# Re-timing of the per-part operand building, combining, storing and residual save in the convolution FFN's parts loop

A Trainium2 kernel in Tile, reviewed for correctness before it was run.

## The reference

~~~python
import math
import jax, jax.numpy as jnp
from jax import lax
import numpy as np
D_MODEL = 1024
BATCH = 1
SEQ = 256
DEPTH = 2
DEC_BATCH = 1
DEC_SEQ = 512
PAST_LEN = 128
M_HEADS = 4
M_QK_DIM = 256
M_V_DIM = 256
M_CHUNK = 128
M_IN = 2 * M_HEADS * M_QK_DIM + 2 * M_HEADS * M_V_DIM + 4 * M_HEADS
A_HEADS = 16
A_KV_HEADS = 4
A_GROUP = A_HEADS // A_KV_HEADS
A_HEAD_DIM = 64
WINDOW = 128
A_BLOCK = 128
A_SPAN = A_BLOCK + 2 * WINDOW
A_IN = A_HEADS * A_HEAD_DIM + 2 * A_KV_HEADS * A_HEAD_DIM
NUM_BUCKETS = 32
MAX_DISTANCE = 128
D_FF = 2816
CONV_WIDTH = 3
EPS = 1e-6
N_MIXERS = 2
N_MLSTM_LAYERS = (DEPTH + 1) // 2
N_ATTN_LAYERS = DEPTH // 2
kernel_name = 'hybrid_mlstm_swa_convffn_encoder'
def rmsnorm(x, g):
    xf = x.astype(jnp.float32)
    y = xf * lax.rsqrt(jnp.mean(xf * xf, axis=-1, keepdims=True) + EPS)
    return (y * g.astype(jnp.float32)).astype(x.dtype)
def mlstm_scan(q, k, v, ig, lf):
    B, H, S, DK = q.shape
    DV = v.shape[-1]
    nc = S // M_CHUNK
    chunk = lambda t: jnp.moveaxis(t.reshape(B, H, nc, M_CHUNK, *t.shape[3:]), 2, 0)
    xs = (chunk(q), chunk(k), chunk(v), chunk(ig), chunk(lf))
    tril = jnp.tril(jnp.ones((M_CHUNK, M_CHUNK), dtype=bool))
    def step(carry, inp):
        C, n, m = carry
        qc, kc, vc, igc, lfc = inp
        b = jnp.cumsum(lfc, axis=-1)
        log_d = b[..., :, None] - b[..., None, :] + igc[..., None, :]
        log_d = jnp.where(tril, log_d, -jnp.inf)
        m_inter = b + m[..., None]
        m_t = jnp.maximum(jnp.max(log_d, axis=-1), m_inter)
        s = jnp.einsum('bhtd,bhsd->bhts', qc, kc) * jnp.exp(log_d - m_t[..., None])
        w_inter = jnp.exp(m_inter - m_t)[..., None]
        num = jnp.einsum('bhts,bhse->bhte', s, vc) + w_inter * jnp.einsum('bhtd,bhde->bhte', qc, C)
        den = jnp.sum(s, axis=-1, keepdims=True) + w_inter * jnp.einsum('bhtd,bhd->bht', qc, n)[..., None]
        h = num / jnp.maximum(jnp.abs(den), jnp.exp(-m_t)[..., None])
        b_last = b[..., -1]
        log_w = b_last[..., None] - b + igc
        m_new = jnp.maximum(b_last + m, jnp.max(log_w, axis=-1))
        decay = jnp.exp(b_last + m - m_new)
        w = jnp.exp(log_w - m_new[..., None])
        C_new = decay[..., None, None] * C + jnp.einsum('bhs,bhsd,bhse->bhde', w, kc, vc)
        n_new = decay[..., None] * n + jnp.einsum('bhs,bhsd->bhd', w, kc)
        return (C_new, n_new, m_new), h
    init = (jnp.zeros((B, H, DK, DV), jnp.float32), jnp.zeros((B, H, DK), jnp.float32),
            jnp.zeros((B, H), jnp.float32))
    _, hs = lax.scan(step, init, xs)
    return jnp.moveaxis(hs, 0, 2).reshape(B, H, S, DV)
def mlstm_mixer(h, w_in, b_gate, head_g, w_out):
    B, S, _ = h.shape
    qk = M_HEADS * M_QK_DIM
    vw = M_HEADS * M_V_DIM
    proj = h @ w_in
    q = proj[..., :qk]
    k = proj[..., qk:2 * qk]
    v = proj[..., 2 * qk:2 * qk + vw]
    o = proj[..., 2 * qk + vw:2 * qk + 2 * vw]
    gates = (proj[..., 2 * qk + 2 * vw:] + b_gate).astype(jnp.float32).reshape(B, S, 2, 2, M_HEADS)
    gates = jnp.transpose(gates, (2, 3, 0, 4, 1))
    heads = lambda t, d: jnp.transpose(t.reshape(B, S, M_HEADS, d), (0, 2, 1, 3)).astype(jnp.float32)
    qh = heads(q, M_QK_DIM) * (M_QK_DIM ** -0.5)
    kh = heads(k, M_QK_DIM)
    vh = heads(v, M_V_DIM)
    h_fwd = mlstm_scan(qh, kh, vh, gates[0, 0], jax.nn.log_sigmoid(gates[0, 1]))
    rev = lambda t: jnp.flip(t, axis=2)
    h_bwd = rev(mlstm_scan(rev(qh), rev(kh), rev(vh), rev(gates[1, 0]),
                           rev(jax.nn.log_sigmoid(gates[1, 1]))))
    hs = h_fwd + h_bwd
    hs = hs * lax.rsqrt(jnp.mean(hs * hs, axis=-1, keepdims=True) + EPS) * head_g.astype(jnp.float32)[None, :, None, :]
    hs = jnp.transpose(hs, (0, 2, 1, 3)).reshape(B, S, vw).astype(h.dtype)
    return (hs * jax.nn.sigmoid(o)) @ w_out
def t5_bucket(rel):
    nb = NUM_BUCKETS // 2
    max_exact = nb // 2
    ret = jnp.where(rel > 0, nb, 0)
    n = jnp.abs(rel)
    nf = jnp.maximum(n, 1).astype(jnp.float32)
    large = max_exact + (jnp.log(nf / max_exact) / math.log(MAX_DISTANCE / max_exact)
                         * (nb - max_exact)).astype(jnp.int32)
    large = jnp.minimum(large, nb - 1)
    return ret + jnp.where(n < max_exact, n, large)
def swa_mixer(h, w_in, sink, rel_bias, w_out):
    B, S, _ = h.shape
    qw = A_HEADS * A_HEAD_DIM
    kw = A_KV_HEADS * A_HEAD_DIM
    proj = h @ w_in
    q = proj[..., :qw].reshape(B, S, A_KV_HEADS, A_GROUP, A_HEAD_DIM)
    k = proj[..., qw:qw + kw].reshape(B, S, A_KV_HEADS, A_HEAD_DIM)
    v = proj[..., qw + kw:].reshape(B, S, A_KV_HEADS, A_HEAD_DIM)
    k_pad = jnp.pad(k, ((0, 0), (WINDOW, WINDOW), (0, 0), (0, 0)))
    v_pad = jnp.pad(v, ((0, 0), (WINDOW, WINDOW), (0, 0), (0, 0)))
    a_idx = jnp.arange(A_BLOCK)[:, None]
    c_idx = jnp.arange(A_SPAN)[None, :]
    rel = c_idx - WINDOW - a_idx
    band = jnp.abs(rel) <= WINDOW
    bias = jnp.transpose(rel_bias.astype(jnp.float32)[t5_bucket(rel)], (2, 0, 1))
    bias = bias.reshape(A_KV_HEADS, A_GROUP, A_BLOCK, A_SPAN)
    sink_l = sink.astype(jnp.float32).reshape(1, A_KV_HEADS, A_GROUP, 1, 1)
    scale = A_HEAD_DIM ** -0.5
    def block(i):
        qb = lax.dynamic_slice_in_dim(q, i * A_BLOCK, A_BLOCK, axis=1)
        kb = lax.dynamic_slice_in_dim(k_pad, i * A_BLOCK, A_SPAN, axis=1)
        vb = lax.dynamic_slice_in_dim(v_pad, i * A_BLOCK, A_SPAN, axis=1)
        s = jnp.einsum('bqkgd,bckd->bkgqc', qb, kb).astype(jnp.float32) * scale + bias
        key_pos = i * A_BLOCK - WINDOW + jnp.arange(A_SPAN)
        valid = band & ((key_pos >= 0) & (key_pos < S))[None, :]
        s = jnp.where(valid, s, -jnp.inf)
        m = jnp.maximum(jnp.max(s, axis=-1, keepdims=True), sink_l)
        p = jnp.exp(s - m)
        denom = jnp.sum(p, axis=-1, keepdims=True) + jnp.exp(sink_l - m)
        ob = jnp.einsum('bkgqc,bckd->bqkgd', p / denom, vb.astype(jnp.float32))
        return ob.astype(h.dtype)
    outs = lax.map(block, jnp.arange(S // A_BLOCK))
    outs = jnp.moveaxis(outs, 0, 1).reshape(B, S, qw)
    return outs @ w_out
def conv_ffn(h, w_up, conv_w, conv_b, w_down):
    u = h @ w_up
    u = lax.conv_general_dilated(u, conv_w[:, None, :], window_strides=(1,),
                                 padding=((CONV_WIDTH // 2, CONV_WIDTH // 2),),
                                 dimension_numbers=('NWC', 'WIO', 'NWC'),
                                 feature_group_count=2 * D_FF) + conv_b
    g = u[..., :D_FF]
    val = u[..., D_FF:]
    return (jax.nn.silu(g) * val) @ w_down
def trunk(x, c, adaln_w, adaln_b, norm_g, mlstm_w_in, mlstm_b_gate, mlstm_head_g, mlstm_w_out,
          attn_w_in, attn_sink, attn_w_out, rel_bias, ffn_w_up, ffn_conv_w, ffn_conv_b, ffn_w_down,
          final_g):
    for l in range(DEPTH):
        mod = jax.nn.silu(c) @ adaln_w[l] + adaln_b[l]
        sh1, sc1, g1, sh2, sc2, g2 = [t[:, None, :] for t in jnp.split(mod, 6, axis=-1)]
        h = rmsnorm(x, norm_g[l, 0]) * (1 + sc1) + sh1
        if l % N_MIXERS == 0:
            j = l // N_MIXERS
            y = mlstm_mixer(h, mlstm_w_in[j], mlstm_b_gate[j], mlstm_head_g[j], mlstm_w_out[j])
        else:
            j = l // N_MIXERS
            y = swa_mixer(h, attn_w_in[j], attn_sink[j], rel_bias, attn_w_out[j])
        x = x + g1 * y
        h = rmsnorm(x, norm_g[l, 1]) * (1 + sc2) + sh2
        x = x + g2 * conv_ffn(h, ffn_w_up[l], ffn_conv_w[l], ffn_conv_b[l], ffn_w_down[l])
    return rmsnorm(x, final_g)
def setup_inputs(seed: int = 0) -> dict:
    key = jax.random.key(seed)
    ks = jax.random.split(key, 24)
    nrm = lambda k, shape, s: jax.random.normal(k, shape, jnp.float32) * s
    d = D_MODEL
    ig_bias = nrm(ks[6], (N_MLSTM_LAYERS, 2, 1, M_HEADS), 0.1)
    f_bias = 3.0 + 3.0 * jax.random.uniform(ks[7], (N_MLSTM_LAYERS, 2, 1, M_HEADS), jnp.float32)
    b_gate = jnp.concatenate([ig_bias, f_bias], axis=2).reshape(N_MLSTM_LAYERS, 4 * M_HEADS)
    return {
        'x_prompt': nrm(ks[0], (BATCH, SEQ, d), 1.0),
        'x_sample': nrm(ks[1], (DEC_BATCH, DEC_SEQ, d), 1.0),
        'c_prompt': nrm(ks[2], (BATCH, d), 1.0),
        'c_sample': nrm(ks[3], (DEC_BATCH, d), 1.0),
        'adaln_w': nrm(ks[4], (DEPTH, d, 6 * d), 0.5 * d ** -0.5),
        'adaln_b': nrm(ks[5], (DEPTH, 6 * d), 0.02),
        'norm_g': 1.0 + nrm(ks[8], (DEPTH, 2, d), 0.05),
        'mlstm_w_in': nrm(ks[9], (N_MLSTM_LAYERS, d, M_IN), d ** -0.5),
        'mlstm_b_gate': b_gate,
        'mlstm_head_g': 1.0 + nrm(ks[10], (N_MLSTM_LAYERS, M_HEADS, M_V_DIM), 0.05),
        'mlstm_w_out': nrm(ks[11], (N_MLSTM_LAYERS, M_HEADS * M_V_DIM, d), (M_HEADS * M_V_DIM) ** -0.5),
        'attn_w_in': nrm(ks[12], (N_ATTN_LAYERS, d, A_IN), d ** -0.5),
        'attn_sink': nrm(ks[13], (N_ATTN_LAYERS, A_HEADS), 0.5),
        'attn_w_out': nrm(ks[14], (N_ATTN_LAYERS, A_HEADS * A_HEAD_DIM, d), (A_HEADS * A_HEAD_DIM) ** -0.5),
        'rel_bias': nrm(ks[15], (NUM_BUCKETS, A_HEADS), 0.5),
        'ffn_w_up': nrm(ks[16], (DEPTH, d, 2 * D_FF), d ** -0.5),
        'ffn_conv_w': nrm(ks[17], (DEPTH, CONV_WIDTH, 2 * D_FF), CONV_WIDTH ** -0.5),
        'ffn_conv_b': nrm(ks[18], (DEPTH, 2 * D_FF), 0.02),
        'ffn_w_down': nrm(ks[19], (DEPTH, D_FF, d), D_FF ** -0.5),
        'final_g': 1.0 + nrm(ks[20], (d,), 0.05),
    }
def reference(x_prompt, x_sample, c_prompt, c_sample, adaln_w, adaln_b, norm_g, mlstm_w_in,
              mlstm_b_gate, mlstm_head_g, mlstm_w_out, attn_w_in, attn_sink, attn_w_out, rel_bias,
              ffn_w_up, ffn_conv_w, ffn_conv_b, ffn_w_down, final_g):
    y_prompt = trunk(x_prompt, c_prompt, adaln_w, adaln_b, norm_g, mlstm_w_in, mlstm_b_gate,
                     mlstm_head_g, mlstm_w_out, attn_w_in, attn_sink, attn_w_out, rel_bias,
                     ffn_w_up, ffn_conv_w, ffn_conv_b, ffn_w_down, final_g)
    y_sample = trunk(x_sample, c_sample, adaln_w, adaln_b, norm_g, mlstm_w_in, mlstm_b_gate,
                     mlstm_head_g, mlstm_w_out, attn_w_in, attn_sink, attn_w_out, rel_bias,
                     ffn_w_up, ffn_conv_w, ffn_conv_b, ffn_w_down, final_g)
    return (y_prompt, y_sample)
_drawn_inputs = setup_inputs
def setup_inputs(seed=0):
    import zlib
    import numpy as np
    out = dict(_drawn_inputs(seed))
    spreads = {}
    factors = {'mlstm_head_g': 6.641, 'attn_sink': 40.988, 'rel_bias': 2.807, 'ffn_conv_b': 7.192}
    for name, (base, spread) in spreads.items():
        noise = np.random.default_rng([zlib.crc32(name.encode()), seed]).standard_normal(out[name].shape)
        drawn = base * np.exp(spread * noise) if base else spread * noise
        out[name] = __import__('jax').numpy.asarray(drawn.astype(out[name].dtype))
    for name, factor in factors.items():
        out[name] = (out[name] * factor).astype(out[name].dtype)
    return out
~~~

## The kernel before

This version passed the check below.

Parts that the change does not touch are left out, as marked.

~~~python
from contextlib import ExitStack, contextmanager, nullcontext
from itertools import chain
import numpy as np
import concourse.bacc as bacc
import concourse.bass as bass
import concourse.tile as tile
from concourse import mybir
from concourse.bass_utils import run_bass_kernel_spmd
F32 = mybir.dt.float32
R = mybir.dt.float32r
AF = mybir.ActivationFunctionType
ALU = mybir.AluOpType
P = 128
D = 1024
KC = D // P
T = 768
SEQS = ((256, 768), (0, 256))
SAMPLE, PROMPT = (256, 768, 0), (0, 256, 1)
RANGES = ((256, 512, 0), (512, 768, 0), PROMPT)
H = T // 2
HALVES = ((0, H, None), (H, T, None))
GAP = 4
TG = T + GAP
DEPTH = 2
FF = 2816
FC = FF // P
NPART = FC // 2
SOLO = 2
NBLK = 8
EPS = 1e-6
LAG = 3
GROUP = 3
AHEAD = 6
HELD = float("inf")
BIG = 1.0e30
WINDOW = 128
NG = 0
AB = NG + 32
CW = AB + 96
CB = CW + 264
HG = CB + 88
FG = HG + 8
SK = FG + 8
BG = SK + 16
CT = BG + 2
NCST = CT + 16
ID = 0
MF = ID + P
MB = MF + P
OH = MB + P
NKC = OH + 512
U_MIN = 0
U_MOUT = 16
U_AIN = 20
U_AOUT = 26
U_FFN = 30
N_UNITS = U_FFN + DEPTH * NPART * 3
PAIRED = (0, 4, 1, 5, 2, 6, 3, 7)
def col(t):
    return t + (GAP if t >= 256 else 0)
def pieces(c0, c1):
    return [(max(c0, s0), min(c1, s1), q) for q, (s0, s1) in enumerate(SEQS) if max(c0, s0) < min(c1, s1)]
class Norm:
# ... lines 64 to 96 left out
    def stages(self):
# ... lines 98 to 101 left out
        if pm is not None:
            self.begin(KC)
        else:
            pm = net.pa()
            for b in range(nb):
                for i, sq in enumerate(self.sums):
                    net.mm(pm[:, 2 * b : 2 * b + 2], sq[:, b * P : (b + 1) * P], net.inv, i == 0, i == len(self.sums) - 1)
        r = net.nt.tile([P, nb], F32, tag="nr", name=net.nm("nr"), bufs=3)
        mean = pm[:, : 2 * nb].rearrange("p (b s) -> p b s", s=2)[:, :, 0]
        if self.last:
            nc.scalar.activation(r, mean, AF.Copy, bias=EPS)
        else:
            nc.vector.tensor_scalar(r, mean, EPS, None, ALU.add)
        nc.gpsimd.tensor_tensor(r, r, net.mhalf[:, :nb], ALU.pow)
        yield 2.0
        pr = net.pa()[:, : self.n]
# ... lines 118 to 125 left out
class Net:
    def __init__(self, tc, ctx, io):
        self.tc, self.nc, self.io = tc, tc.nc, io
        pool = lambda n, **k: ctx.enter_context(tc.tile_pool(name=n, bufs=1, **k))
# ... lines 130 to 134 left out
        self.psp = pool("psum", space=bass.MemoryType.PSUM)
        self.dp = pool("scratch", space=bass.MemoryType.DRAM)
        self.turn = 0
        self.n = 0
# ... lines 139 to 141 left out
    def start(self, rng, gen):
        self.pend.append([next(gen), rng, gen])
    def tick(self, us):
        for p in list(self.pend):
            if p[0] is not HELD:
                p[0] -= us
            if p[0] <= 0:
                p[0] = next(p[2], None)
                if p[0] is None:
                    self.pend.remove(p)
    def advance(self, rng, until=None):
        for p in list(self.pend):
            while p[1] == rng and p[0] != until:
                p[0] = next(p[2], None)
                if p[0] is None:
                    self.pend.remove(p)
# ... lines 158 to 173 left out
    def banks(self, fixed):
        with self.tc.tile_pool(name="ps", bufs=1, space=bass.MemoryType.PSUM, reuse_waits="tile") as self.pb:
            self.bank = [self.pb.tile([P, 512], F32, name=self.nm("ps")) for _ in range(4)] if fixed else None
            yield
    def ps(self):
        if self.bank is None:
            return self.pb.tile([P, 512], F32, tag="ps", name=self.nm("ps"), bufs=4)
        self.turn += 1
        return self.bank[self.turn % 4]
    def pa(self):
        return self.psp.tile([P, 512], F32, tag="pa", name=self.nm("pa"), bufs=4)
    def slab(self, shape, dt=F32):
        return self.big.tile(shape, dt, tag="slab", name=self.nm("slab"), bufs=6)
    def tmp(self, shape, dt=F32):
        return self.nt.tile(shape, dt, tag="nt", name=self.nm("nt"), bufs=8)
    def cst(self, col, n=1):
        return self.cstt[:, col : col + n]
    def mm(self, out, lhsT, rhs, start, stop):
        self.nc.tensor.matmul(out, lhsT, rhs, start=start, stop=stop)
    def fp_copy_split(self, hi, lo, src, scale=None):
        nc = self.nc
        if scale is None:
            nc.scalar.copy(hi, src)
            return nc.vector.tensor_tensor(lo, src, hi.bitcast(F32), ALU.subtract)
        else:
            nc.scalar.activation(hi, src, AF.Copy, scale=scale)
            return nc.vector.scalar_tensor_tensor(lo, src, scale, hi.bitcast(F32), ALU.mult, ALU.subtract)
    def raw(self, src):
        t = self.stg.tile([P, 1024], F32, tag="raw", name=self.nm("raw"), bufs=5)
        self.nc.sync.dma_start(t, src)
        return t
    def load(self, u, h):
        return self.raw(self.io["w"][u, :, h * 1024 : (h + 1) * 1024])
    def split(self, src):
        hi = self.stg.tile([P, 1024], R, tag="whi", name=self.nm("whi"), bufs=3)
        lo = self.stg.tile([P, 1024], R, tag="wlo", name=self.nm("wlo"), bufs=3)
        self.fp_copy_split(hi, lo, src)
        return hi, lo
    def halves(self, u):
        for h in range(2):
            yield h, self.early.pop((u, h), None) or self.split(self.load(u, h))
    def ahead(self, u, h):
        self.early[u, h] = self.split(self.load(u, h))
    def step(self, gen, n=1):
        for _ in range(n):
            next(gen, None)
    def gemmT(self, w, q):
        for o in self.gemmT_steps(w, q):
            pass
        self.tick((5.2, 2.6)[q])
        return o
    def gemmT_steps(self, w, q, bank=None):
        s0, s1 = SEQS[q]
        wh, wl = (t.rearrange("p (k m) -> p k m", k=KC) for t in w)
        o = (bank or self.ps())[:, : s1 - s0]
        for k in range(KC):
            ah, al = self.hh[:, k, s0:s1], self.hl[:, k, s0:s1]
# ... lines 231 to 234 left out
    def window(self, items):
        bank = {}
        for rng in RANGES:
            self.ready(rng)
            c0, c1, q = rng
            s0, s1 = SEQS[q]
            for i, (w, consume) in enumerate(items):
                if (i, q) not in bank:
                    bank[i, q] = self.pa() if q else self.ps()
                wh, wl = (t.rearrange("p (k m) -> p k m", k=KC) for t in w)
                o = bank[i, q][:, c0 - s0 : c1 - s0]
                for k in range(KC):
                    ah, al = self.hh[:, k, c0:c1], self.hl[:, k, c0:c1]
# ... lines 248 to 251 left out
                if c1 == s1:
                    consume(q, bank[i, q][:, : s1 - s0])
    def gemmN(self, u, evac):
        ws = []
# ... lines 256 to 267 left out
    def setup(self):
        nc, io, cp = self.nc, self.io, self.cp
        self.cstt = cp.tile([P, NCST], F32, name="cstt")
        nc.sync.dma_start(self.cstt, io["cst"])
        self.kct = cp.tile([P, 3 * P], F32, name="kct")
        nc.sync.dma_start(self.kct[:, :P], io["kc"][:, :P])
        self.ident = self.kct[:, ID : ID + P]
        self.ones = cp.tile([P, P], F32, name="ones")
        nc.vector.memset(self.ones, 1.0)
        self.inv = cp.tile([P, 2], F32, name="inv")
        nc.vector.memset(self.inv, 1.0 / D)
        self.mhalf = cp.tile([P, 8], F32, name="mhalf")
        nc.vector.memset(self.mhalf, -0.5)
        self.silc = cp.tile([P, KC, 32], F32, name="silc")
# ... lines 282 to 285 left out
        self.mod = [cp.tile([P, 48, 2], F32, name=f"mod{l}") for l in range(DEPTH)]
        self.gain = [[cp.tile([P, KC, 2], F32, name=f"gain{l}{i}") for i in range(2)] for l in range(DEPTH)]
        self.zh = self.hp.tile([P, 4, 4, H], R, name="zh")
        self.zl = self.hp.tile([P, 4, 4, H], R, name="zl")
        flat = lambda z: z.rearrange("p a b c -> p (a b c)").rearrange("p (k t) -> p k t", k=KC)
        self.hh, self.hl = flat(self.zh), flat(self.zl)
    def load_x(self, src, ranges=RANGES, xt=None):
        xt = xt or [self.slab([P, 4, T]) for _ in range(2)]
        for c0, c1, _ in ranges:
            for i in range(2):
                self.nc.sync.dma_start(xt[i][:, :, c0:c1], src[:, 4 * i : 4 * i + 4, c0:c1])
        return xt
    def save_x(self, xt, dst, rng):
        c0, c1, _ = rng
        for i in range(2):
            self.nc.sync.dma_start(dst[:, 4 * i : 4 * i + 4, c0:c1], xt[i][:, :, c0:c1])
    def adaln(self, l, th):
        nc = self.nc
# ... lines 304 to 327 left out
        sb = self.stg.tile([P, 2, 256], F32, tag="raw", name=self.nm("sb"), bufs=5)
# ... lines 329 to 352 left out
    def adaln_g(self, l, grp):
# ... lines 354 to 372 left out
        sb = self.stg.tile([P, 2, P], F32, tag="raw", name=self.nm("sb"), bufs=5)
# ... lines 374 to 391 left out
    def adaln_v(self, l, pool):
# ... lines 393 to 400 left out
        for grp, k in rows:
            if k == 0:
                acc = pool.tile([P, 2, 1024], F32, tag="ada", name=self.nm("ada"), bufs=1)
# ... lines 404 to 421 left out
            sb = self.stg.tile([P, 2, 256], F32, tag="raw", name=self.nm("sb"), bufs=5)
# ... lines 423 to 481 left out
    def resid(self, xt, o, l, gc, c, rng):
        c0, c1, q = rng
        x = xt[c // 4][:, c % 4, c0:c1]
        self.nc.vector.scalar_tensor_tensor(x, o, self.mod[l][:, gc + c, q : q + 1], x, ALU.mult, ALU.add)
    def out_proj(self, u0, act, xt, l, apply):
        def tiles():
            kept = []
# ... lines 489 to 526 left out
    def mlstm(self, pool, gw, xt):
        nc, io = self.nc, self.io
        T6 = T // P
        G = 36
        A = self.slab([P, 4, T])
        B = self.slab([P, 4, T])
# ... lines 533 to 569 left out
        md = self.dp.tile([G, T], F32, name="mrows")
        nc.sync.dma_start(md, M)
        aT = pool.tile([P, T6, G], F32, name="aT")
        eT = pool.tile([P, T6, G], F32, name="eT")
# ... lines 574 to 579 left out
        for h in range(4):
# ... lines 581 to 622 left out
            for q, (s0, s1) in enumerate(SEQS):
                n = (s1 - s0) // P
                for j in range(n):
                    kj = s0 // P + j
                    ks = slice(kj * P, (kj + 1) * P)
                    S = self.pa()[:, : s1 - s0]
# ... lines 629 to 634 left out
                    E = pool.tile([P, 640], F32, tag="E", name=self.nm("E"), bufs=2)
# ... lines 636 to 646 left out
                    if q == 0:
                        t = [pool.tile([P, 640], R, tag="PT", name=self.nm("PT"), bufs=8) for _ in range(2)]
# ... lines 649 to 665 left out
            ss = pool.tile([P, T6], F32, tag="ss", name=self.nm("ss"), bufs=2)
            for q, (s0, s1) in enumerate(SEQS):
# ... lines 668 to 670 left out
                for i in range(n):
                    ti = s0 // P + i
                    hs = pool.tile([P, 256], F32, tag="hs", name=self.nm("hs"), bufs=4)
                    hq.append(hs)
                    dn = pool.tile([P, 2], F32, tag="dn", name=self.nm("dn"), bufs=4)
# ... lines 676 to 693 left out
                    sq = pool.tile([P, 256], F32, tag="sq", name=self.nm("sq"), bufs=1)
# ... lines 695 to 712 left out
        for u in range(4):
            for c, w in self.halves(U_MIN + 12 + u):
                ch = 2 * u + c
                for q, (s0, s1) in enumerate(SEQS):
                    o = self.gemmT(w, q)
                    self.step(self.fill)
                    sg = pool.tile([P, s1 - s0], F32, tag="E", name=self.nm("sg"), bufs=2)
# ... lines 720 to 723 left out
    def swa(self, pool):
        nc, io = self.nc, self.io
        self.turn = 3
        oh = pool.tile([33, 512], F32, tag="t", name="oh", bufs=4)
        nc.sync.dma_start(oh, io["kc"][0:33, OH : OH + 512])
        rb = pool.tile([33, 16], F32, name="rb")
        nc.vector.memset(rb[32:33], 1.0)
        nc.sync.dma_start(rb[0:32], io["rel_bias"])
        def halves2(o, hh, ll, p0):
            src = o[p0 : p0 + 64]
            for b in (p0, 64 - p0):
# ... lines 735 to 764 left out
        bs = pool.tile([16, 512], F32, tag="t", name="bs", bufs=4)
        nc.scalar.activation(bs, pb, AF.Copy, scale=-1.0)
        nsk = pool.tile([P, 16], F32, name="nsk")
        nc.vector.tensor_scalar(nsk, self.cst(SK, 16), -1.0, None, ALU.mult)
        bd = self.dp.tile([16, 512], F32, name="brow")
        nc.sync.dma_start(bd, bs)
        v = pool.tile([P, T // P, 256], F32, name="vn")
# ... lines 772 to 813 left out
        def scores(b):
            j, kv = b.j, b.j // 2
            if j not in bias:
                bias[j] = []
                for e in range(2):
                    bt = pool.tile([P, 384], F32, tag="bt", name=self.nm("bt"), bufs=3)
# ... lines 820 to 827 left out
            K = b.K
            b.t = t = pool.tile([P, 2, 386], F32, tag="t", name=self.nm("t"), bufs=4)
            nc.scalar.copy(t[:, :, K : K + 1], nsk[:, 2 * j : 2 * j + 2].unsqueeze(2))
            st = pool.tile([P, 6], F32, tag="st", name=self.nm("st"), bufs=6)
            low, sm, rd = (st[:, 2 * z : 2 * z + 2] for z in range(3))
            for e in range(2):
                S = self.pa()[:, :K]
# ... lines 835 to 849 left out
        def flip(b):
            b.pt = pool.tile([P, 2, 384], F32, tag="pt", name=self.nm("pt"), bufs=5)
# ... lines 852 to 904 left out
    def combined(self, l, i, pool):
        nc = self.nc
        one = lambda dt: pool.tile([P, H], dt, tag="bq", name=self.nm("bq"), bufs=8)
# ... lines 908 to 920 left out
        def apply(x, pr, rng):
# ... lines 922 to 931 left out
            dsh = pool.tile([P, 4], F32, name="dsh")
# ... lines 933 to 935 left out
            def scale(c):
                stt(held[:, c], x(c), self.gain[l][i][:, c, q : q + 1], pr, ALU.mult, ALU.mult)
            late = []
            def put_late(j, k, src):
# ... lines 940 to 943 left out
            def flush():
                while late:
                    nc.vector.tensor_tensor(*late.pop(), ALU.subtract)
            for k in range(4):
                scale(k)
                stt(full[k], held[:, k], sh(k), full[k], ALU.add, ALU.subtract)
                put_late(self.T1, k, full[k])
                yield HELD
# ... lines 952 to 956 left out
            for k in range(4):
                stt(full[k], held[:, 4 + k], sh(4 + k), full[k], ALU.add, ALU.subtract)
                put_late(self.T2, k, full[k])
                yield HELD
            for k in range(4):
                nc.vector.tensor_tensor(full[4 + k], full[4 + k], full[k], ALU.subtract)
                put_late(self.T4, k, full[4 + k])
                yield HELD
            self.b22 = [[one(R) for _ in range(4)] for _ in range(2)]
            for k in range(4):
                hi, lo = self.b22[0][k], self.b22[1][k]
                nc.scalar.activation(hi, held[:, 4 + k], AF.Identity, bias=sh(4 + k))
                flush()
                stt(lo, held[:, 4 + k], sh(4 + k), hi.bitcast(F32), ALU.add, ALU.subtract)
            yield HELD
            for k in range(4):
                stt(held[:, k], held[:, 4 + k], dsh[:, k : k + 1], held[:, k], ALU.add, ALU.subtract)
                put_late(self.T3, k, held[:, k])
                yield HELD
            flush()
# ... lines 977 to 990 left out
    def evict(self, r, o):
        for p0, p1, _ in pieces(0, H):
            self.nc.scalar.copy(r[:, col(p0) : col(p0) + p1 - p0], o[:, p0:p1])
    def outset(self, o, w, r1):
        part = lambda i: [t[:, 512 * i : 512 * (i + 1)] for t in w]
        self.quarters(o, part(0), self.B11, True)
        self.nc.scalar.copy(r1[:, col(H) :], o)
        yield
        self.quarters(o, part(1), self.B21, False)
        self.evict(r1, o)
    def pair(self, pool, u, bank, rows, rest=False, behind=None):
        nc = self.nc
        r1, r2 = rows
        rb, ra = (self.load(u, h) for h in (1, 0))
        q = [t[:, 512 * i : 512 * (i + 1)] for t in (ra, rb) for i in range(2)]
        tt = nc.gpsimd.tensor_tensor
        with self.tc.issue_after(self.summed.ins) if self.summed else nullcontext():
            tt(q[2], q[2], q[3], ALU.add)
        if not rest:
            wa = self.split(ra)
        tt(q[0], q[2], q[0], ALU.subtract)
        tt(q[1], q[1], q[0], ALU.subtract)
        s1h, s1l = (pool.tile([P, 512], R, tag=t, name=self.nm(t), bufs=1) for t in ("s1h", "s1l"))
        part = lambda w, i: [t[:, 512 * i : 512 * (i + 1)] for t in w]
        fork = r1[:, col(H) :]
        if not rest:
            fork = a = bank(0)
            self.quarters(a, part(wa, 0), self.B11, True)
        self.fp_copy_split(s1h, s1l, q[2])
        self.summed = tt(q[2], q[3], q[0], ALU.subtract)
        wc = self.split(ra)
        e, b = bank(1), bank(2)
        fork = nc.scalar.copy(b, fork)
        with self.tc.issue_after(fork.ins):
            wb = self.split(rb)
        p5 = self.tmp([P, H])
# ... lines 1027 to 1031 left out
        self.quarters(b, part(wc, 0), self.T2, False)
        d = bank(3)
        fork = nc.scalar.copy(d, b)
        if behind:
            with self.tc.issue_after(fork.ins):
                behind()
        if rest:
            fifth()
        else:
            self.quarters(a, part(wa, 1), self.B21, False)
            self.evict(r1, a)
        self.quarters(d, part(wb, 0), self.T3, False)
        u3 = self.tmp([P, H])
        nc.scalar.copy(u3, d)
        self.quarters(b, part(wc, 1), self.B22, False)
        nc.vector.tensor_tensor(r1[:, col(H) :], b, p5, ALU.add)
        nc.vector.tensor_tensor(r2[:, col(H) :], e, u3, ALU.add)
        self.quarters(d, part(wb, 1), self.T4, False)
        self.evict(r2, d)
    def blocked(self, l, xt, u, yd, xf):
        nc = self.nc
        w = self.io["w"]
        sd = [self.dp.tile([NBLK // 2, P, 1024], F32, name=f"sd{l}{i}") for i in range(2)]
        def given(i):
            return lambda k: w[u + 3 * k : u + 3 * k + 4 : 3, :, 512 * i : 512 * (i + 1)].rearrange("k p c -> p k c")
        def saved(i):
            return lambda k: sd[i][k // 2].rearrange("p (k c) -> p k c", k=2)
        a11, a12, a21, a22 = (given(i) for i in range(4))
        gp, tt = nc.gpsimd.tensor_tensor, nc.vector.tensor_tensor
        stream = [
            (6, a21, a22, gp, ALU.add, 0),
            (0, a11, None, None, None, None),
            (2, a12, None, None, None, None),
            (4, saved(0), a11, gp, ALU.subtract, 1),
            (1, a11, a21, tt, ALU.subtract, None),
            (3, a12, saved(1), tt, ALU.subtract, None),
            (5, a22, None, None, None, None),
        ]
        K = range(NBLK)
        parts, ys = {}, {}
        def fetch(i, some=(0, 1, 2)):
# ... lines 1073 to 1075 left out
            if i not in ys:
                ys[i] = self.slab([P, NBLK - 1, H])
            for j in some:
                k, n = ((0, 4), (4, 2), (6, 1))[j]
                nc.sync.dma_start(ys[i][:, k : k + n], yd[j][:, :, z].rearrange("k p t -> p k t"))
        def raw(src):
            t = self.stg.tile([P, 1024], F32, tag="raw", name=self.nm("raw"), bufs=5)
            nc.sync.dma_start(t.rearrange("p (k c) -> p k c", k=2), src)
            return t
        def ready(i):
# ... lines 1086 to 1088 left out
            for k in K:
                if k % 2 == 0:
                    r = raw(a(k))
                    if b:
                        op(r, r, raw(b(k)), how)
                    if keep is not None:
                        nc.gpsimd.dma_start(sd[keep][k // 2], r)
                    wt = self.split(r)
                y = [self.tmp([P, H], R) for _ in range(2)]
                self.fp_copy_split(*y, ys[i][:, k] if k < K[-1] else self.final[:, z])
                parts[i, k] = [t[:, 512 * (k % 2) : 512 * (k % 2 + 1)] for t in wt], y
        fetch(0, (0, 1))
        yield
        fetch(0, (2,))
        yield
        fetch(1)
        X = [self.pa()[:, :H] for _ in range(4)]
        Y = [self.bank[c][:, :H] for c in range(4)]
        def add(c, c0, o):
            for p0, p1, q in pieces(c0, c0 + H):
                self.resid(xt, o[:, p0 - c0 : p1 - c0], l, 40, c, (p0, p1, q))
        late = [(c, k) for k in K[:-2] for c in range(4)] + [(c, k) for c in range(4) for k in K[-2:]]
        soon = [(c, k) for c in range(4) for k in K[:2]] + [(c, k) for k in K[2:] for c in range(4)]
        steps = [
            (X, late, True, lambda c: (add(c, H, X[c]), add(c + 4, H, X[c]))),
            (Y, late, True, lambda c: nc.scalar.copy(X[c], Y[c])),
            (Y, soon, False, lambda c: add(c, 0, Y[c])),
# ... lines 1116 to 1121 left out
        ready(0)
        xt[:] = self.load_x(xf)
        for i, (o, order, start, done) in enumerate(steps):
            ready(i + 1)
            fetch(i + 2)
            with self.tc.manual_schedule(engines={mybir.EngineType.PE}):
                for c, k in order:
                    (wh, wl), (yh, yl) = parts[i, k]
# ... lines 1130 to 1133 left out
                    if k == K[-1]:
                        done(c)
    def prepare(self, u0):
        flat = [z.rearrange("p j k t -> p (j k t)") for z in (self.zh, self.zl)]
        place = lambda j: [z[:, j : j + 1024] for z in flat]
        wa, ahead = place(0), [place(12 * H), place(4 * H)]
        for to, u in zip((wa, *ahead), (u0 + 1, u0 + 3, u0 + 4)):
            self.fp_copy_split(*to, self.load(u, 0))
        return wa, ahead
    def head(self, u0, last_tile, pool, urows, mark, early):
# ... lines 1144 to 1147 left out
        s1 = [
            [pool.tile([P, 512], R, tag=t, name=self.nm(t), bufs=1) for t in ("s1h", "s1l")],
            [spare[:, 512 * z : 512 * (z + 1)] for z in range(2)],
        ]
        rows = [[urows[0][:, 2 * i + j] for j in range(2)] for i in range(2)]
        ra, rb = [None] * 2, [None] * 2
        ra[0], rb[0] = (self.load(u0, h) for h in range(2))
        ra[1], rb[1] = (self.load(u0 + 1, h) for h in range(2))
        q = [[t[:, 512 * i : 512 * (i + 1)] for t in ab for i in range(2)] for ab in zip(ra, rb)]
        wa, wc, wb = [None, wa2], [None] * 2, [None] * 2
        fixed = lambda i: self.bank[i][:, :H]
        banks = [[fixed(i) for i in (1, 2, 3)]]
        for t in banks[0][1:]:
            mark(t)
        def sums(i):
            tt = nc.vector.tensor_tensor
            s2, s4, s1_, a22 = q[i]
            tt(s1_, s1_, a22, ALU.add)
            nc.scalar.copy(s1[i][0], s1_)
            tt(s2, s1_, s2, ALU.subtract)
            tt(s4, s4, s2, ALU.subtract)
            tt(s1[i][1], s1_, s1[i][0].bitcast(F32), ALU.subtract)
            tt(s1_, a22, s2, ALU.subtract)
        def split(src, to=None):
            hi, lo = to or (self.stg.tile([P, 1024], R, tag=t, name=self.nm(t), bufs=3) for t in ("whi", "wlo"))
            nc.scalar.copy(hi, src)
            return (hi, lo), lambda: nc.vector.tensor_tensor(lo, src, hi.bitcast(F32), ALU.subtract)
        tt = nc.vector.tensor_tensor
        p5, u3 = ([self.tmp([P, H]) for _ in range(2)] for _ in range(2))
        wa[0] = self.split(ra[0])
        sums(0)
# ... lines 1179 to 1181 left out
        norm = self.take(HALVES[1])
        step = lambda n=1: [next(norm, None) for _ in range(n)]
        first = self.outset(fixed(0), wa[0], rows[0][0])
        next(first)
        step()
        sums(1)
        wc[1] = self.split(ra[1])
        next(first, None)
        step()
        pa = lambda: self.pa()[:, :H]
        second = self.outset(pa(), wa[1], rows[1][0])
        next(second)
        step()
        third = self.outset(pa(), ahead[0], urows[1][:, 0])
        next(third)
        step()
        next(second, None)
        step()
        next(third, None)
        fourth = self.outset(pa(), ahead[1], urows[1][:, 2])
        next(fourth)
        fork = lambda i: nc.scalar.copy(banks[i][1], rows[i][0][:, col(H) :])
        fork(0)
        step()
# ... lines 1206 to 1208 left out
        step()
        next(fourth, None)
        step()
        banks.append([pa() for _ in range(3)])
# ... lines 1213 to 1219 left out
        (e, b, d), (e2, b2, d2) = banks
        (r1, r2), (r3, r4) = rows
        second_half = lambda r: r[:, col(H) :]
        self.quarters(b, part(wc[0], 0), self.T2, False)
        step(2)
# ... lines 1225 to 1235 left out
        self.quarters(d, part(wb[0], 0), self.T3, False)
        act = nc.scalar.copy(u3[0], d)
        self.quarters(d2, part(wb[1], 0), self.T3, False, low)
        dve = tt(second_half(r1), b, p5[0], ALU.add)
        nc.scalar.copy(u3[1], d2)
        tt(second_half(r2), e, u3[0], ALU.add)
        tt(second_half(r3), b2, p5[1], ALU.add)
        self.quarters(d, part(wb[0], 1), self.T4, False)
        self.evict(r2, d)
        tt(second_half(r4), e2, u3[1], ALU.add)
        self.quarters(d2, part(wb[1], 1), self.T4, False)
        self.evict(r4, d2)
        return act.ins, dve.ins
    def ffn(self, l, xt, pool, last_tile, apply, keep=None):
        nc = self.nc
        u0 = U_FFN + l * NPART * 3
        self.summed = None
        early = self.prepare(u0)
        next(last_tile)
        urows = [self.slab([P, 4, TG]) for _ in range(2)]
        for urow in urows:
            nc.gpsimd.memset(urow[:, :, 256 : 256 + GAP], 0.0)
        behind = []
        later = {}
        def chained(*fs):
            return lambda: [f() for f in fs if f]
        def conv(u, y, ch):
            cb = self.cst(CB + l * 44 + ch)
            w = lambda tap: self.cst(CW + (l * 44 + ch) * 3 + tap)
            nc.scalar.activation(y, u, AF.Identity, bias=cb, scale=w(1))
            stt = nc.vector.scalar_tensor_tensor
            stt(y[:, 1:], u[:, :-1], w(0), y[:, 1:], ALU.mult, ALU.add)
            stt(y[:, :-1], u[:, 1:], w(2), y[:, :-1], ALU.mult, ALU.add)
        held = []
        def silu(yrow):
            for j in range(2):
                nc.scalar.activation(yrow[:, j], yrow[:, j], AF.Silu)
        yd = [self.dp.tile([n, P, 7, H], F32, name=f"yd{l}{n}") for n in (4, 2, 1)]
        def operands(yrow, k):
            s = self.slab([P, 7, H])
            for j in range(2):
                row = s[:, 2 * j : 2 * j + 2].rearrange("p z t -> p (z t)")
                for p0, p1, _ in pieces(0, T):
                    b = slice(col(p0), col(p0) + p1 - p0)
                    nc.gpsimd.tensor_tensor(row[:, p0:p1], yrow[:, 2 + j, b], yrow[:, j, b], ALU.mult)
            def combine():
                b11, t3, b21, b22, t2, t4, t1 = (s[:, z] for z in range(7))
                tt = nc.vector.tensor_tensor
                tt(t3, b22, t3, ALU.subtract)
                tt(t2, b11, t3, ALU.add)
                tt(t1, b22, t2, ALU.subtract)
                tt(t4, b21, t2, ALU.subtract)
                if k < NBLK - 1:
                    nc.sync.dma_start(yd[k // 2 - 1][k % 2] if k > 3 else yd[0][k], s)
                else:
                    self.final = s
            later[SOLO + k + 2, 0] = combine
        def product(yrow, g):
            for j in range(2):
                y = yrow[:, 2 + j]
                nc.gpsimd.tensor_tensor(y, y, yrow[:, j], ALU.mult)
                self.fp_copy_split(g[:, 0, j], g[:, 1, j], y)
        def up(p):
            urow = urows[0] if p == 0 else urows[1]
            fixed = lambda i: self.bank[i][:, :H]
            if p == 0:
                eng = mybir.EngineType
                self.ready(HALVES[0])
                with self.tc.manual_schedule(engines={eng.PE, eng.Activation, eng.DVE}):
                    behind[:] = self.head(u0, last_tile, pool, urows, mark, early)
            yrow = self.slab([P, 4, TG])
            g = None if SOLO <= p < SOLO + NBLK else self.slab([P, 2, 2, TG], R)
            for i in range(2):
                if p:
                    rows = [urow[:, 2 * i + j] for j in range(2)]
                    with ExitStack() as order:
                        then = [f for f in (held.pop() if held else None, later.pop((p, i), None)) if f]
                        for ins in behind[2 * i :] if p == 1 else ():
                            order.enter_context(self.tc.issue_after(ins))
                        other = p == i == 1
                        bank = lambda j: self.pa()[:, :H] if j == 1 and other else fixed(j)
                        self.pair(pool, u0 + 3 * p + i, bank, rows, p == 1, lambda: [f() for f in then])
                for j in range(2):
                    conv(urow[:, 2 * i + j], yrow[:, 2 * i + j], i * FC + 2 * p + j)
                if i == 0:
                    held.append(lambda: silu(yrow))
                    if p == NPART - 1:
                        next(tail)
            if g is None:
                later[p + 1, 1] = chained(later.get((p + 1, 1)), lambda: operands(yrow, p - SOLO))
            elif p:
                product(yrow, g)
            else:
                gate = held.pop()
                held.append(lambda: (gate(), product(yrow, g)))
            return g
        def mark(t):
            hi, _ = self.quarter(self.B11)
            self.mm(t, hi[0][:, :P], hi[0], True, True)
        def down(p, g):
            ws = (w for _, w in self.halves(u0 + 3 * p + 2))
            chunk = lambda w, i: [t[:, 512 * i : 512 * (i + 1)] for t in w]
            def tile(w, c, rng):
# ... lines 1339 to 1341 left out
                for i in range(2):
                    wh, wl = chunk(w, i)
                    gh, gl = (g[:, z, i, col(s0) : col(s0) + s1 - s0] for z in range(2))
                    self.mm(o, wh[:, cs], gh, i == 0, False)
                    self.mm(o, wh[:, cs], gl, False, False)
                    self.mm(o, wl[:, cs], gh, False, i == 1)
                self.resid(xt, o, l, 40, c, rng)
            if p < NPART - 1:
                for h, w in enumerate(ws):
                    for rng in SAMPLE, PROMPT:
# ... lines 1352 to 1354 left out
            ws = list(ws)
            for rng in RANGES:
                final = keep is None and rng is RANGES[-1]
                norm = Norm(
                    self, xt, rng, apply, KC if final else 2, final,
                    None if keep is not None else nc.vector, 0.0 if keep is None or rng is RANGES[-1] else 1.3,
                )
                for c in range(KC):
                    tile(ws[c // 4], c, rng)
                    norm.square(c)
                    if final and c > 1:
                        norm.begin(c - 1)
                    self.tick(0.65)
                if keep is not None:
                    self.save_x(xt, keep, rng)
                self.start(rng, norm.stages())
        xf = self.dp.tile([P, KC, T], F32, name=f"xf{l}")
        tail = self.blocked(l, xt, u0 + 3 * SOLO + 2, yd, xf)
        prev = None
        for p in range(NPART):
            if p == NPART - 1:
                next(tail)
            g = up(p)
            if prev is not None:
                down(*prev)
            if p == SOLO:
                later[p + 2, 1] = chained(later.get((p + 2, 1)), lambda: [self.save_x(xt, xf, rng) for rng in RANGES])
            prev = (p, g) if g is not None else None
        later.pop((NPART, 0))()
        for _ in tail:
            pass
        down(*prev)
    def run(self):
        tc = self.tc
        self.setup()
        with self.banks(False), tc.tile_pool(name="mlstm", bufs=1) as pool:
            act = self.first(pool)
        xs = self.dp.tile([P, KC, T], F32, name="xs")
        for l in range(DEPTH):
            with self.banks(True):
                if l == 1:
                    with tc.tile_pool(name="swa", bufs=1, reuse_waits="tile") as pool:
                        act = self.swa(pool)
                self.block(l, act, xs)
        self.advance(RANGES[-1])
        for rng in RANGES:
            self.ready(rng)
    def block(self, l, act, xs):
        with self.tc.tile_pool(name="ffn", bufs=1, reuse_waits="tile") as pool:
            self.yh = pool.tile([P, 2, 4, H], R, name="yh")
            self.yl = pool.tile([P, 2, 4, H], R, name="yl")
            xt = self.load_x((self.io["x"], xs)[l])
            last_tile = self.out_proj((U_MOUT, U_AOUT)[l], act, xt, l, self.combined(l, 1, pool))
            next(last_tile)
            self.ffn(l, xt, pool, last_tile, (self.modulated(1, 0), self.output)[l], (xs, None)[l])
    def first(self, pool):
        x = self.io["x"]
        xt = self.load_x(x, RANGES[:1])
        ada = self.adaln(0, 0)
        steps = lambda n: [next(ada, None) for _ in range(n)]
        Norm(self, xt, RANGES[0], self.scaled).run()
        steps(4)
        self.load_x(x, RANGES[1:2], xt)
        steps(2)
        Norm(self, xt, RANGES[1], self.scaled).run()
        self.graw = self.raw(self.io["wg"])
        steps(2)
        gates = self.split(self.graw)
        for rng in RANGES[:2]:
            self.modulate(xt, rng, 0, 0)
        self.fillp = chain(*(self.adaln_g(0, grp) for grp in range(2, 6)))
# ... lines 1426 to 1439 left out
def _buckets():
    out = np.zeros(511, np.int64)
    edges = [8, 12, 16, 23, 32, 46, 64, 91]
    for i in range(511):
        rel = i - 255
        n = abs(rel)
        b = n if n < 8 else 7 + sum(n >= e for e in edges)
        out[i] = b + (16 if rel > 0 else 0)
    return out
def _shape_constants():
# ... lines 1450 to 1460 left out
def _pack(inp):
# ... lines 1462 to 1483 left out
    for h in range(4):
        for i in range(3):
            f = _unit_N if i == 2 else _unit_T
            w[U_MIN + 3 * h + i] = f(wi[:, i * D + h * 256 : i * D + (h + 1) * 256])
        w[U_MIN + 12 + h] = _unit_T(wi[:, 3 * D + h * 256 : 3 * D + (h + 1) * 256])
# ... lines 1489 to 1512 left out
def build(arr):
    from contextlib import ExitStack
    nc = bacc.Bacc("TRN2", target_bir_lowering=False, num_devices=1, dynamic_dma_scratch_size=1024)
    io = {
        n: nc.dram_tensor(f"in_{n}_dram", a.shape, mybir.dt.from_np(a.dtype), kind="ExternalInput").ap()
        for n, a in arr.items()
    }
    io["y"] = nc.dram_tensor("out_0_dram", (P, KC, T), F32, kind="ExternalOutput").ap()
# ... lines 1521 to 1533 left out
~~~

## The change

The change takes the preparation of the blocked down projection's activation operands out of the pair's `behind` hook and gives each step its own place on its engine. Pool products are queued behind the pair's weight sums, Vector combinations behind the pair's last row addition, and the stores and the residual save behind the pair's weight loads. Each operand slab is built and combined in one place and, but for the last, stored one part later. The fetch of the last stored block moves to after the parts loop, so the tail generator needs only one early step.

~~~diff
--- before.py
+++ after.py
@@ -199,9 +199,9 @@
             nc.scalar.activation(hi, src, AF.Copy, scale=scale)
             return nc.vector.scalar_tensor_tensor(lo, src, scale, hi.bitcast(F32), ALU.mult, ALU.subtract)
     def raw(self, src):
         t = self.stg.tile([P, 1024], F32, tag="raw", name=self.nm("raw"), bufs=5)
-        self.nc.sync.dma_start(t, src)
+        self.loaded = self.nc.sync.dma_start(t, src)
         return t
     def load(self, u, h):
         return self.raw(self.io["w"][u, :, h * 1024 : (h + 1) * 1024])
     def split(self, src):
@@ -1044,9 +1044,9 @@
         u3 = self.tmp([P, H])
         nc.scalar.copy(u3, d)
         self.quarters(b, part(wc, 1), self.B22, False)
         nc.vector.tensor_tensor(r1[:, col(H) :], b, p5, ALU.add)
-        nc.vector.tensor_tensor(r2[:, col(H) :], e, u3, ALU.add)
+        self.added = nc.vector.tensor_tensor(r2[:, col(H) :], e, u3, ALU.add)
         self.quarters(d, part(wb, 1), self.T4, False)
         self.evict(r2, d)
     def blocked(self, l, xt, u, yd, xf):
         nc = self.nc
@@ -1099,9 +1099,8 @@
                 parts[i, k] = [t[:, 512 * (k % 2) : 512 * (k % 2 + 1)] for t in wt], y
         fetch(0, (0, 1))
         yield
         fetch(0, (2,))
-        yield
         fetch(1)
         X = [self.pa()[:, :H] for _ in range(4)]
         Y = [self.bank[c][:, :H] for c in range(4)]
         def add(c, c0, o):
@@ -1256,10 +1255,9 @@
         for urow in urows:
             nc.gpsimd.memset(urow[:, :, 256 : 256 + GAP], 0.0)
         behind = []
         later = {}
-        def chained(*fs):
-            return lambda: [f() for f in fs if f]
+        moves = {}
         def conv(u, y, ch):
             cb = self.cst(CB + l * 44 + ch)
             w = lambda tap: self.cst(CW + (l * 44 + ch) * 3 + tap)
             nc.scalar.activation(y, u, AF.Identity, bias=cb, scale=w(1))
@@ -1269,28 +1267,39 @@
         held = []
         def silu(yrow):
             for j in range(2):
                 nc.scalar.activation(yrow[:, j], yrow[:, j], AF.Silu)
+        xf = self.dp.tile([P, KC, T], F32, name=f"xf{l}")
         yd = [self.dp.tile([n, P, 7, H], F32, name=f"yd{l}{n}") for n in (4, 2, 1)]
         def operands(yrow, k):
             s = self.slab([P, 7, H])
             for j in range(2):
                 row = s[:, 2 * j : 2 * j + 2].rearrange("p z t -> p (z t)")
                 for p0, p1, _ in pieces(0, T):
                     b = slice(col(p0), col(p0) + p1 - p0)
-                    nc.gpsimd.tensor_tensor(row[:, p0:p1], yrow[:, 2 + j, b], yrow[:, j, b], ALU.mult)
-            def combine():
-                b11, t3, b21, b22, t2, t4, t1 = (s[:, z] for z in range(7))
-                tt = nc.vector.tensor_tensor
-                tt(t3, b22, t3, ALU.subtract)
-                tt(t2, b11, t3, ALU.add)
-                tt(t1, b22, t2, ALU.subtract)
-                tt(t4, b21, t2, ALU.subtract)
-                if k < NBLK - 1:
-                    nc.sync.dma_start(yd[k // 2 - 1][k % 2] if k > 3 else yd[0][k], s)
-                else:
-                    self.final = s
-            later[SOLO + k + 2, 0] = combine
+                    self.summed = nc.gpsimd.tensor_tensor(row[:, p0:p1], yrow[:, 2 + j, b], yrow[:, j, b], ALU.mult)
+            return s
+        def combine(s):
+            b11, t3, b21, b22, t2, t4, t1 = (s[:, z] for z in range(7))
+            tt = nc.vector.tensor_tensor
+            tt(t3, b22, t3, ALU.subtract)
+            tt(t2, b11, t3, ALU.add)
+            tt(t1, b22, t2, ALU.subtract)
+            tt(t4, b21, t2, ALU.subtract)
+        def store(s, k):
+            nc.sync.dma_start(yd[k // 2 - 1][k % 2] if k > 3 else yd[0][k], s)
+        def gather(yrow, k):
+            with self.tc.issue_after(self.summed.ins):
+                s = operands(yrow, k)
+            with self.tc.issue_after(self.added.ins):
+                combine(s)
+            if k == NBLK - 1:
+                self.final = s
+            else:
+                later[SOLO + k + 2, 1] = lambda: store(s, k)
+        def put_by():
+            for rng in RANGES:
+                self.save_x(xt, xf, rng)
         def product(yrow, g):
             for j in range(2):
                 y = yrow[:, 2 + j]
                 nc.gpsimd.tensor_tensor(y, y, yrow[:, j], ALU.mult)
@@ -1308,22 +1317,24 @@
             for i in range(2):
                 if p:
                     rows = [urow[:, 2 * i + j] for j in range(2)]
                     with ExitStack() as order:
-                        then = [f for f in (held.pop() if held else None, later.pop((p, i), None)) if f]
                         for ins in behind[2 * i :] if p == 1 else ():
                             order.enter_context(self.tc.issue_after(ins))
                         other = p == i == 1
                         bank = lambda j: self.pa()[:, :H] if j == 1 and other else fixed(j)
-                        self.pair(pool, u0 + 3 * p + i, bank, rows, p == 1, lambda: [f() for f in then])
+                        self.pair(pool, u0 + 3 * p + i, bank, rows, p == 1, held.pop() if held else None)
+                    if (p, i) in moves:
+                        gather(*moves.pop((p, i)))
+                    if (p, i) in later:
+                        with self.tc.issue_after(self.loaded.ins):
+                            later.pop((p, i))()
                 for j in range(2):
                     conv(urow[:, 2 * i + j], yrow[:, 2 * i + j], i * FC + 2 * p + j)
                 if i == 0:
                     held.append(lambda: silu(yrow))
-                    if p == NPART - 1:
-                        next(tail)
             if g is None:
-                later[p + 1, 1] = chained(later.get((p + 1, 1)), lambda: operands(yrow, p - SOLO))
+                moves[p + 1, 1] = yrow, p - SOLO
             elif p:
                 product(yrow, g)
             else:
                 gate = held.pop()
@@ -1367,9 +1378,8 @@
                     self.tick(0.65)
                 if keep is not None:
                     self.save_x(xt, keep, rng)
                 self.start(rng, norm.stages())
-        xf = self.dp.tile([P, KC, T], F32, name=f"xf{l}")
         tail = self.blocked(l, xt, u0 + 3 * SOLO + 2, yd, xf)
         prev = None
         for p in range(NPART):
             if p == NPART - 1:
@@ -1377,11 +1387,10 @@
             g = up(p)
             if prev is not None:
                 down(*prev)
             if p == SOLO:
-                later[p + 2, 1] = chained(later.get((p + 2, 1)), lambda: [self.save_x(xt, xf, rng) for rng in RANGES])
+                later[p + 2, 0] = put_by
             prev = (p, g) if g is not None else None
-        later.pop((NPART, 0))()
         for _ in tail:
             pass
         down(*prev)
     def run(self):
~~~

## The check

The check is the build for the chip, then a run in the instruction-level simulator with its race detector on. The run must end, and the outputs must be finite and agree with the reference within bounds. The ways it can end:

A. it passes
B. a data race: two accesses to the same memory (SBUF, PSUM or DRAM) that nothing orders, a PSUM bank conflict among them
C. a semaphore race: a wait that different increments can meet, or an increment or clear that is not ordered with a wait and can change what the wait sees
D. deadlock or hang: instructions wait on each other for ever, whether the build finds the cycle, the simulator stops, or the run times out
E. NaN or inf turns up in an output or on the way
F. wrong values: finite, but they differ from the reference by more than the check allows
G. a read of memory that was never written or still holds another tile's data, or an access out of bounds
H. the build refuses the kernel: no space, an operand or instruction that the hardware rules do not allow, or a check of the builder such as low-precision accumulation
I. the chip stops the program with an error

## The review, before the run

The change moves work and adds issue-order edges; no arithmetic changes. The risks are lost or doubled hooks, a slot deadlock on tag `slab` (6 slots), a cycle through the new edges, and DRAM order on `yd` and `xf`.

**Hooks, trip by trip.** `moves[p + 1, 1]` is set for p = 2..9, so `gather` runs at (3,1)..(10,1) with k = 0..7. For k = 0..6 it sets `later[SOLO + k + 2, 1]`, which is (4,1)..(10,1). Each entry is popped one part after it was made. `put_by` sits alone at `later[4, 0]`, so no key collides. k = 7 sets `self.final` at (10,1), before the tail reads it, so dropping `later.pop((NPART, 0))()` loses nothing. `held.pop() if held else None` still gives silu at i = 1 and gate plus product at (1,0).

**Tail generator.** One `yield` and one `next(tail)` are removed together. `fetch(0, (0, 1))`, ahead of up(10), reads blocks 0..5; block 5 is stored at (9,1). Block 6 is stored at (10,1), and `fetch(0, (2,))` now runs after the loop. Every DRAM read therefore follows its write in traced order, and Tile orders the accesses to these pool tiles.

**Residual.** `put_by` reads `xt` at (4,0). The last writer before it is down(1), traced after up(2). No down runs for parts 2..9, and `xt[:] = self.load_x(xf)` comes in the tail. `xf` is only created earlier, under the same name.

**Slab slots, in first-write order:**
- s0 at (3,1): two xt, urows[1], yrow2, yrow3 and s0 make 6. This need is unchanged.
- yrow4 takes the slot of yrow2 after the products of s0, or a saved xt slot.
- s1 at (4,1): s0 may still be held, since its store is traced after `gather` and may finish later. `put_by` at (4,0) has freed both xt slots, so s1 fits.
- Steady state: urows[1], two yrows and two s tiles make 5.
- s7 at (10,1): urows[1], yrow9, s6, ys[0], yrow10 and s7 make exactly 6. It needs s5 stored at (9,1) and yrow8 released by the products of s6; both come earlier.
- g10, ys[1] and the reloaded xt: with s7 and ys[0] held, the total is again 6 once yrow10 and urows[1] are released.

The s7 step is tight and deserves the least trust. Neither of the two releases that it needs waits on a later instruction.

**Issue-order cycles.** Pool runs the pair's sums, then `operands`, then the next pair's sums, through the reassigned `self.summed`. `operands` needs an earlier yrow and a slab slot freed by earlier stores. A store waits behind `self.loaded`, the load of `ra` in the pair just traced. That load needs one of 5 `raw` slots, freed by splits and sums of earlier pairs. No path leads forward to the next pair. `combine` follows `self.added` on Vector and depends only on `operands`. The enclosing `with self.tc.issue_after(self.summed.ins)` takes its argument before `operands` reassigns the name.

**Edges hiding a needed wait.** The ends of each new edge touch different tiles: raw against slab, urow against s, raw load against s store, raw load against the save of `xt` to `xf`. No data dependency is replaced by an order-only edge.

**Reads of unwritten data.** `operands` fills planes 0..3 over all of `pieces(0, T)`, and `combine` fills 4..6. Only then is the whole slab stored.

**Names.** Both shown uses of `chained` and the inner `next(tail)` are gone. `self.added` and `self.loaded` are set by the pair just before use. `.ins` on a `dma_start` result is new here; it is used as on the compute instructions.

**Numerics and PSUM.** The products, subtractions and their order within a slab are the same. No bank allocation moves: X is still taken after the loop.

Chances: A 89%, B 2%, C 1%, D 4%, E 0.5%, F 1%, G 1%, H 1%, I 0.5%.
Forecast: A

## The result

The version passed the check.

## An earlier try

An earlier version of this change produced NaN or inf:

~~~text
NonfiniteError: yd01_5143 has 49152 nan elements, 100%
~~~

From that version to this one:

~~~diff
--- before.py
+++ after.py
@@ -1094,19 +1094,18 @@
                     if keep is not None:
                         nc.gpsimd.dma_start(sd[keep][k // 2], r)
                     wt = self.split(r)
                 y = [self.tmp([P, H], R) for _ in range(2)]
                 self.fp_copy_split(*y, ys[i][:, k] if k < K[-1] else self.final[:, z])
                 parts[i, k] = [t[:, 512 * (k % 2) : 512 * (k % 2 + 1)] for t in wt], y
         fetch(0, (0, 1))
         yield
         fetch(0, (2,))
-        yield
         fetch(1)
         X = [self.pa()[:, :H] for _ in range(4)]
         Y = [self.bank[c][:, :H] for c in range(4)]
         def add(c, c0, o):
             for p0, p1, q in pieces(c0, c0 + H):
                 self.resid(xt, o[:, p0 - c0 : p1 - c0], l, 40, c, (p0, p1, q))
         late = [(c, k) for k in K[:-2] for c in range(4)] + [(c, k) for c in range(4) for k in K[-2:]]
         soon = [(c, k) for c in range(4) for k in K[:2]] + [(c, k) for k in K[2:] for c in range(4)]
         steps = [
@@ -1271,19 +1270,19 @@
                 nc.scalar.activation(yrow[:, j], yrow[:, j], AF.Silu)
         xf = self.dp.tile([P, KC, T], F32, name=f"xf{l}")
         yd = [self.dp.tile([n, P, 7, H], F32, name=f"yd{l}{n}") for n in (4, 2, 1)]
         def operands(yrow, k):
             s = self.slab([P, 7, H])
             for j in range(2):
                 row = s[:, 2 * j : 2 * j + 2].rearrange("p z t -> p (z t)")
                 for p0, p1, _ in pieces(0, T):
                     b = slice(col(p0), col(p0) + p1 - p0)
-                    nc.gpsimd.tensor_tensor(row[:, p0:p1], yrow[:, 2 + j, b], yrow[:, j, b], ALU.mult)
+                    self.summed = nc.gpsimd.tensor_tensor(row[:, p0:p1], yrow[:, 2 + j, b], yrow[:, j, b], ALU.mult)
             return s
         def combine(s):
             b11, t3, b21, b22, t2, t4, t1 = (s[:, z] for z in range(7))
             tt = nc.vector.tensor_tensor
             tt(t3, b22, t3, ALU.subtract)
             tt(t2, b11, t3, ALU.add)
             tt(t1, b22, t2, ALU.subtract)
             tt(t4, b21, t2, ALU.subtract)
         def store(s, k):
@@ -1327,20 +1326,18 @@
                     if (p, i) in moves:
                         gather(*moves.pop((p, i)))
                     if (p, i) in later:
                         with self.tc.issue_after(self.loaded.ins):
                             later.pop((p, i))()
                 for j in range(2):
                     conv(urow[:, 2 * i + j], yrow[:, 2 * i + j], i * FC + 2 * p + j)
                 if i == 0:
                     held.append(lambda: silu(yrow))
-                    if p == NPART - 1:
-                        next(tail)
             if g is None:
                 moves[p + 1, 1] = yrow, p - SOLO
             elif p:
                 product(yrow, g)
             else:
                 gate = held.pop()
                 held.append(lambda: (gate(), product(yrow, g)))
             return g
         def mark(t):
~~~

## Why

**Block 6: its store must be traced before its fetch.** The earlier try decides this point. `NPART` is 11, so the last part is p = 10. `gather` for k = 6 runs at (9,1) and sets `later[SOLO + k + 2, 1]`, which is (10,1), so `store` writes `yd[2]`, the tile named `yd01` in layer 0, at (10,1).

The earlier try kept the second `yield` and, at i == 0 of the last part, the inner `next(tail)`. That call ran `fetch(0, (2,))` at (10,0), before the store was traced. A read traced before a write gets no dependency on it, so it found memory that was never written: "yd01_5143 has 49152 nan elements, 100%". The count is 128 × 384, one plane of one block.

The version before the change kept the same early fetch safely, because its `combine` stored block 6 inside the pair at (10,0), ahead of `next(tail)`. The move of the store to index 1 broke that pairing. The passing version removes the inner `next(tail)` and the second `yield`, so `fetch(0, (2,))` runs in `for _ in tail:` after `up(10)`. Blocks 0 to 5 are stored by (9,1), before the remaining `next(tail)` that precedes `up(10)`.

**The residual and its key.** `put_by` sits at `later[p + 2, 0]` with p = 2, so it runs at (4,0). `gather` for k = 0 sets `later[4, 1]` at (3,1). Had `put_by` stayed at index 1, that plain assignment would have overwritten it, since `chained` is gone. `xf` would then never be written and `xt[:] = self.load_x(xf)` would read unwritten DRAM (not run).

**Slab slots.** `slab` has `bufs=6`. When s1 is first written at (4,1), urows[1], yrow3, yrow4 and s0 hold at most four slots, and the two `xt` slots are free once the saves traced at (4,0) finish. At (10,1), urows[1], yrow9, yrow10, s6, s7 and ys[0] make exactly six. s6 may still be held there, since its store is traced after `gather` and may finish later, but s7 takes the sixth slot and needs nothing from that store.

**The last block.** k = 7 sets `self.final = s` at (10,1), before `ready` in the tail reads it. The former call at `(NPART, 0)` is therefore not needed.

**Issue edges.** `issue_after` adds order-only edges on one engine. Each edge starts at an instruction already traced, such as `self.added` or `self.loaded` of the pair just before. `with self.tc.issue_after(self.summed.ins):` reads its argument before `operands` reassigns it. Waits for data still come from the tile accesses.

**What stays open.** The second difference from the earlier try, `self.summed` set inside `operands`, alters only where the next pair's sums are queued. It does not move the early read, and no run shown tests it alone. Nor does any run shown settle the speed gained or the margin in slots.

## On a chip

The pass leaves open whether the stores to `yd` and `xf` and their later reads stay ordered on a chip. The Trainium skill's page "DMA: Bandwidth & Descriptors" says that sharing a queue or engine does not order two DMAs and that only the full completion count does, so this rests on the waits generated from the traced order. No chip run is shown.

## The review in hindsight

The forecast was right. The deciding step was the tail generator paragraph: "Block 6 is stored at (10,1), and `fetch(0, (2,))` now runs after the loop." It counted the store of block 6 to a part and an index and set it against the place of the fetch. That is exactly the order the earlier try had wrong.

The hook count was also done by key, with "so no key collides", which closes the overwriting of `put_by`.

One point was left unsaid. The review gave the least trust to the s7 slot step, whose six slots it had already counted and closed. The place where the earlier try failed is the fetch of block 6, whose store had moved from (10,0) to (10,1). The review noted that one `yield` and one `next(tail)` "are removed together" but did not say that the removal is needed for correctness once the store has moved. Running the old `next(tail)` at (10,0) against the new store key would have shown it.

## What to carry to other kernels

When a store moves to a later hook, list every load of that buffer and compare trip and index, including loads started by advancing a generator. Dependencies follow the traced order, so a load traced before its store gets no wait for it and reads what the buffer held before, here memory that was never written. The earlier try failed this way after its store moved by one index while the `next(tail)` stayed. Where hooks live in a dictionary, also check that no later assignment uses the same key.
